# A change to a kernel

A Trainium2 kernel in raw Bass. Each change is traced through the code before it is run; then its result is given, and at the end why.

## The inputs

From the reference program:

~~~python
D_MODEL = 1024
BATCH = 1
SEQ = 256
DEPTH = 1
CHUNK = 64
CONV_K = 4
GDN_HEADS = D_MODEL // 128
GDN_DK = 128
GDN_DV = 128
GDN_QK = GDN_HEADS * GDN_DK
GDN_V = GDN_HEADS * GDN_DV
GDN_CONV_CH = 2 * GDN_QK + GDN_V
SSD_P = 64
SSD_HEADS = D_MODEL // SSD_P
SSD_G = 2
SSD_N = 128
SSD_INNER = SSD_HEADS * SSD_P
SSD_BC = SSD_G * SSD_N
SSD_CONV_CH = SSD_INNER + 2 * SSD_BC
MIX_WIDTH = GDN_V + SSD_INNER
IN_WIDTH = GDN_CONV_CH + GDN_V + 2 * GDN_HEADS + SSD_INNER + SSD_CONV_CH + SSD_HEADS
N_EXPERTS = 32
TOP_K = 4
D_FF = D_MODEL
SWIGLU_ALPHA = 1.702
SWIGLU_LIMIT = 7.0
EXPERT_BLOCK = 128
EPS = 1e-6
_first_inputs = first_inputs
_narrow_inputs = first_inputs
NSA_HEADS = 8
NSA_KV_GROUPS = 2
NSA_HEADS_PER_GROUP = NSA_HEADS // NSA_KV_GROUPS
NSA_HEAD_DIM = 64
CMP_BLOCK = 32
CMP_STRIDE = 16
CMP_RATIO = CMP_BLOCK // CMP_STRIDE
CMP_HIDDEN = 256
SLC_BLOCK = 64
SLC_TOPK = 16
WINDOW = 512
Q_BLOCK = 128
GLA_HEADS = 4
GLA_KEY_DIM = 64
GLA_VAL_DIM = 128
GLA_RANK = 16
def setup_inputs(seed=0):
    out = dict(first_inputs(seed))
    for name, value in second_inputs(seed + 1).items():
        if name != "x":
            out[name + "_2"] = value
    return out
def setup_inputs(seed=0):
    import zlib
    import numpy as np
    out = dict(_drawn_inputs(seed))
    spreads = {}
    factors = {'ssd_d': 8.0,
     'g_mix_2': 8.0,
     'cmp_pos_k_2': 38.218,
     'cmp_w1_k_2': 4.803,
     'cmp_b1_k_2': 64.0,
     'cmp_w2_k_2': 4.559,
     'cmp_b2_k_2': 64.0,
     'cmp_pos_v_2': 33.275,
     'cmp_b1_v_2': 33.64,
     'cmp_b2_v_2': 33.611,
     'gla_b_a_2': 8.0,
     'gla_norm_g_2': 8.0,
     'g_ffn_2': 5.455,
     'b_grp_2': 64.0,
     'b_exp_2': 24.296,
     'g_final_2': 8.287}
    for name, (base, spread) in spreads.items():
        noise = np.random.default_rng([zlib.crc32(name.encode()), seed]).standard_normal(out[name].shape)
        drawn = base * np.exp(spread * noise) if base else spread * noise
        out[name] = jnp.asarray(drawn.astype(out[name].dtype))
    for name, factor in factors.items():
        out[name] = (out[name] * factor).astype(out[name].dtype)
    return out
~~~

## The kernel

This version passes the check below. Parts that the changes do not touch are left out, as marked.

~~~python
import concourse.bass as bass
from concourse import mybir
from contextlib import ExitStack
import math
F32 = mybir.dt.float32
I32 = mybir.dt.int32
ALU = mybir.AluOpType
ACT = mybir.ActivationFunctionType
X_AXIS = mybir.AxisListType.X
P = 128
D = 1024
T = 2
KD = D // P
# ... lines 14 to 29 left out
def program(nc, a, out):
    V, A, G, M = nc.vector, nc.scalar, nc.gpsimd, nc.tensor
# ... lines 32 to 67 left out
    ps = ctx.enter_context(nc.psum_tensor("ps", [P, 8, 512], F32))
# ... lines 69 to 89 left out
        return c_g(ins)
    def bcast(ap, n):
        return ap.unsqueeze(len(ap.shape)).to_broadcast(list(ap.shape) + [n])
    def rep(ap, n):
        return ap.unsqueeze(1).to_broadcast([ap.shape[0], n] + list(ap.shape[1:]))
    def row_everywhere(ap):
        return ap.partition_broadcast(P)
    eps_t, eps128_t = small[:, 510:511], small[:, 511:512]
    def cols(w, c0, n=512):
        return w[:, c0:c0 + n].rearrange("(k p) n -> p k n", p=P)
    def slot(s, k=KD, n=512):
        v = ring[:, s, 0:k * n]
        return v.rearrange("p (k n) -> p k n", k=k)
    class Ring:
        def __init__(self, name):
            self.full = [sem(f"{name}_slot{s}_full") for s in range(SLOTS)]
            self.chunks, self.newest, self.sent, self.used = [], {}, 0, 0
        def add(self, src, shape, released, s):
            before = self.newest.get(s)
            arrivals = 32 if isinstance(src, list) else 16
            if before is not None:
                arrivals += self.chunks[before][4]
            self.newest[s] = len(self.chunks)
            self.chunks.append((src, shape, released, s, arrivals, before))
        def last_uses(self):
            return [(s, *self.chunks[n][2]) for s, n in sorted(self.newest.items(), key=lambda item: item[1])]
        def load(self, sp, upto):
            while self.sent < min(upto, len(self.chunks)):
                src, (k, w), _, s, _, before = self.chunks[self.sent]
                if before is not None:
                    sp.wait_ge(*self.chunks[before][2])
                if isinstance(src, list):
                    for i in range(2):
                        sp.dma_start(slot(s, k, w)[64 * i:64 * i + 64], src[i]).then_inc(self.full[s], 16)
                else:
                    sp.dma_start(slot(s, k, w), src).then_inc(self.full[s], 16)
                self.sent += 1
        def take(self, pe):
            _, (k, w), _, s, arrivals, _ = self.chunks[self.used]
            pe.wait_ge(self.full[s], arrivals)
            self.used += 1
            return slot(s, k, w)
    w_in, ada_w = a["w_in"][0], a["ada_w"][0]
    ra = Ring("pre1")
    s_ada = sem("ada_chunk_multiplied")
    s_unit = sem("ssd_projection_ready")
    s_gunit = sem("gdn_projection_ready")
    for j in range(4):
        ra.add(cols(ada_w, 512 * j), (KD, 512), (s_ada, j + 1), j)
    for j in range(3):
        ra.add(cols(w_in, C_XBC + 512 * j), (KD, 512), (s_unit, 4 * j + 4), (4, 5, 0)[j])
    for j in range(2):
        ra.add(cols(w_in, C_SZ + 512 * j), (KD, 512), (s_unit, 12 + 2 * j + 2), 1 + j)
    for j in range(6):
        ra.add(cols(w_in, 512 * j), (KD, 512), (s_gunit, 4 * j + 4), j % 3)
    for j in range(2):
        ra.add(cols(w_in, C_GZ + 512 * j), (KD, 512), (s_gunit, 24 + 2 * j + 2), j)
    s_wout = sem("w_out_chunk_multiplied")
    def add_late(j, s):
        ra.add(cols(ada_w, 512 * j), (KD, 512), (s_ada, j + 1), s)
# ... lines 150 to 163 stand in the diff
    xbcT = ar(14336, 12, T * P)
    convw = sb("convw", [P, 36 * 4 + 12 + 8])
    heads = small[:, 0:64]
    wsm = ar(6144, KD, 32)
    rowsA, rowsB = ar(17408, P), ar(17536, P)
    cond = sb("cond", [P, KD, 32])
    mod_part = ar(18688, 512)
    abias = ar(19456, 2 * D)
    n1g = ar(21504, D)
    modA, modB = ar(22528, D), ar(23552, D)
    hn = ar(2048, T, D)
    ss = small[:, 64:66]
    rstd = small[:, 66:68]
    s_const = sem("constants_ready")
    s_rows = sem("parameter_rows_loaded")
    s_small = sem("small_parameters_loaded")
    s_x = sem("x_loaded")
    s_rowsT = sem("parameter_rows_transposed")
    s_cb = sem("condition_ready")
    s_cz = sem("condition_columns_cleared")
    s_part = sem("modulation_sums_taken")
    s_comb = sem("modulation_chunk_ready")
    s_ss = sem("squares_summed")
    s_h = sem("normed_ready")
    s_hT = sem("normed_transposed")
    s_hTt = sem("normed_transposed_taken")
    def modulation_sums(pe, cond, bank):
        w = ra.take(pe)
        for r in range(2):
            for g in range(4):
                last = M.matmul(ps[32 * g:32 * g + 32, bank, :], cond[:, 2 * g + r, :], w[:, 2 * g + r, :],
                                start=(r == 0), stop=(r == 1))
        last.then_inc(s_ada, 1)
    with nc.Block() as block:
        @block.sync
        def _(sp):
            sp.dma_start(rowsA[0:96, :], a["gdn_conv_w"][0].rearrange("k (c p) -> (k c) p", p=P)).then_inc(s_rows, 16)
            sp.dma_start(rowsB[0:48, :], a["ssd_conv_w"][0].rearrange("k (c p) -> (k c) p", p=P)).then_inc(s_rows, 16)
            sp.dma_start(rowsB[48:60, :], a["ssd_conv_b"][0].rearrange("(c p) -> c p", p=P)).then_inc(s_rows, 16)
            sp.dma_start(rowsB[60:68, :], a["c"][0].rearrange("(c p) -> c p", p=P)).then_inc(s_rows, 16)
            sp.dma_start(x_res, a["x"][0].rearrange("(t p) d -> p t d", p=P)).then_inc(s_x, 16)
            ra.load(sp, 2)
            at = 0
            for name, n in (("gdn_dt_bias", 8), ("ssd_dt_bias", 16), ("gdn_a_log", 8), ("ssd_a_log", 16), ("ssd_d", 16)):
                sp.dma_start(heads[:, at:at + n], row_everywhere(a[name][0])).then_inc(s_small, 16)
                at += n
            sp.dma_start(abias, row_everywhere(a["ada_b"][0][0:2 * D])).then_inc(s_small, 16)
            sp.dma_start(n1g, row_everywhere(a["norm1_g"][0])).then_inc(s_small, 16)
            sp.dma_start(wsm[:, :, 0:16], cols(w_in, C_BA, 16)).then_inc(s_small, 16)
            sp.dma_start(wsm[:, :, 16:32], cols(w_in, C_DT, 16)).then_inc(s_small, 16)
            ra.load(sp, 9)
        @block.gpsimd
        def _(pool):
            gg(G.memset(ident[:, :], 0.0))
            G.memset(cond[:, :, :], 0.0).then_inc(s_cz, 1)
            gg(G.memset(tri_le[:, :], 1.0))
            gg(G.memset(tri_lt[:, :], 1.0))
            gg(G.memset(ones[:, :], 1.0))
            gg(G.memset(eps_t, EPS))
            gg(G.memset(eps128_t, EPS * P))
# ... lines 224 to 230 left out
        def _(pe):
# ... lines 232 to 236 left out
            for j in range(4):
                modulation_sums(pe, cond, 4 + j % 2)
                pe.wait_ge(s_part, j + 1)
# ... lines 240 to 247 left out
        def _(act):
# ... lines 249 to 258 left out
            for j in range(4):
                act.wait_ge(s_ada, j + 1)
                if j:
                    act.wait_ge(s_comb, j)
                A.activation(mod_part, ps[:, 4 + j % 2, :], ACT.Copy).then_inc(s_part, 1)
# ... lines 264 to 309 left out
    with nc.Block() as block:
        @block.sync
        def _(sp):
            ra.load(sp, 12)
# ... lines 314 to 330 left out
        def _(pe):
            for j in range(3):
                w = ra.take(pe)
# ... lines 334 to 341 left out
            for n in range(2):
                w = ra.take(pe)
# ... lines 344 to 426 left out
    with nc.Block() as block:
        @block.sync
        def _(sp):
            sp.dma_start(sng, row_everywhere(a["ssd_norm_g"][0])).then_inc(s_p3, 16)
            ra.load(sp, 17)
# ... lines 432 to 440 left out
        def _(pe):
            def toks(t):
                return slice(t * P, (t + 1) * P)
# ... lines 444 to 472 left out
            def group_products(t):
                for g in range(2):
                    M.matmul(ps[:, 5, g * P:(g + 1) * P], xbcT[:, 8 + g, toks(t)], xbcT[:, 10 + g, toks(t)])
                for g in range(2):
                    last = M.transpose(ps[:, 5, (2 + g) * P:(3 + g) * P], xbcT[:, 8 + g, toks(t)], ident[:, :])
                last.then_inc(s_tr, 1)
            def value_transposes(t):
                pe.wait_ge(s_dx, 3 * t + 3)
                for k in range(KD):
                    last = M.transpose(ps[:, 6 + k // 4, (k % 4) * P:(k % 4 + 1) * P], xbcT[:, k, toks(t)], ident[:, :])
                last.then_inc(s_xtr, 1)
            def products(t):
# ... lines 485 to 487 left out
                for g in range(2):
                    if t == 0:
                        last = M.matmul(ps[:, 4 + g, :], b_tok[:, g, :], xde[:, g * 512:(g + 1) * 512])
                    else:
                        last = M.matmul(ps[:, 4 + g, :], xbcT[:, 10 + g, toks(t)], state[:, g, :])
                last.then_inc(s_y3, 1)
            for u in range(24):
                if u % 4 == 0:
                    w = ra.take(pe)
# ... lines 497 to 510 left out
            for n in range(2):
                w = ra.take(pe)
                for t in range(T):
                    for k in range(KD):
                        last = M.matmul(ps[:, 4 + 2 * n + t, :], hT[:, k, toks(t)], w[:, k, :],
# ... lines 516 to 652 left out
    mixT = ar(6144, 16, T * P)
# ... lines 654 to 702 left out
    s_mixg = sem("gdn_mixed_ready")
    s_modt = sem("late_modulation_taken")
    s_mT = sem("mixed_transposed")
    s_mTt = sem("mixed_transposed_taken")
    s_wev = sem("w_out_part_taken")
# ... lines 708 to 748 left out
    def dispatch_tables(dve, rank_bank):
        for t in range(T):
            vv(V.scalar_tensor_tensor(tmpe, ps[:, rank_bank, 32 * t:32 * t + 32], 1.0, sel[:, t, :], ALU.add, ALU.mult))
            for b in range(MAXP):
                vv(V.tensor_scalar(slot_of[:, t, b * NE:(b + 1) * NE], tmpe, -1.0 - b * CAP, None, ALU.add))
                if b:
                    vv(V.tensor_copy(gate_of[:, t, b * NE:(b + 1) * NE], gate_of[:, t, 0:NE]))
            vv(V.memset(slot_of[:, t, NI - 2:NI], -1.0))
            vv(V.memset(gate_of[:, t, NI - 2:NI], 0.0))
        vv(V.tensor_reduce(cmax[:, 0:1], ps[:, rank_bank, 64:96], X_AXIS, ALU.max))
        vv(V.tensor_scalar(cmax[:, 1:2], cmax[:, 0:1], float(CAP), 1.0, ALU.is_gt, ALU.add))
        for b in range(2, MAXP):
            vv(V.scalar_tensor_tensor(cmax[:, 1:2], cmax[:, 0:1], float(b * CAP), cmax[:, 1:2], ALU.is_gt, ALU.add))
        return V.tensor_copy(passes[0:1, 0:1], cmax[0:1, 1:2])
    def rank_matmuls(rank_bank):
        M.matmul(ps[:, rank_bank, 0:32], tri_lt[:, :], sel[:, 0, :])
        M.matmul(ps[:, rank_bank, 32:64], tri_lt[:, :], sel[:, 1, :], start=True, stop=False)
        M.matmul(ps[:, rank_bank, 32:64], ones[:, :], sel[:, 0, :], start=False, stop=True)
        return M.matmul(ps[:, rank_bank, 64:96], ones[:, :], selsum)
    class ExpertLoads:
        def __init__(self, name, chunks, per_done):
            self.name, self.chunks, self.per_done = name, chunks, per_done
            self.steps = SLOTS // per_done
            self.full = [sem(f"{name}_slot{s}_full") for s in range(SLOTS)]
            self.s_done = sem(f"{name}_slots_multiplied")
        def load_first(self, sp, slots):
            for s, freed, count in slots:
                if freed is not None:
                    sp.wait_ge(freed, count)
                src, k, w = self.chunks(0)[s]
                sp.dma_start(slot(s, k, w), src).then_inc(self.full[s], 16)
        def load_rest(self, sp, items):
            n = sp.value_load(passes[0:1, 0:1], min_val=1, max_val=MAXP)
            def load(item, base):
                for s, (src, k, w) in enumerate(self.chunks(item)):
                    sp.wait_ge(self.s_done, base * self.steps + s // self.per_done + 1)
                    sp.dma_start(slot(s, k, w), src).then_inc(self.full[s], 16)
            with sp.Fori(0, items - 1) as q:
                load(q + 1, q)
            with sp.If(n > 1):
                with sp.Fori(0, n - 1) as p:
                    load(0, p * items + items - 1)
                    with sp.Fori(0, items - 1) as q:
                        load(q + 1, p * items + items + q)
        def arrived(self, pe, s, i, k=KD, w=512):
            pe.wait_ge(self.full[s], i * 16 + 16)
            return slot(s, k, w)
    halves = [slice(CAP * j, CAP * (j + 1)) for j in range(2)]
    def by_stripe(v):
        return v.rearrange("p (k q) -> p q k", k=KD)
    def one(w, e):
        return w[e] if isinstance(e, int) else w[bass.ds(e, 1)].rearrange("o r c -> (o r) c")
    w_gu, w_dn, b_gu = a["moe_w_gu"][0], a["moe_w_down"][0], a["moe_b_gu"][0]
    def gate_up_down(e):
        gu = one(w_gu, e).rearrange("(p k) n -> p k n", k=KD)
        dn = one(w_dn, e)
        return ([(gu[:, 2 * j:2 * j + 2, :], 2, 2048) for j in range(4)]
                + [(dn[512 * j:512 * j + 512, :].rearrange("(p k) n -> p k n", k=4), 4, 1024) for j in range(2)])
    loads1 = ExpertLoads("experts1", gate_up_down, 1)
    bdn = ar(17408, D)
    bias_all = ar(5120, 512)
# ... lines 810 to 818 stand in the diff
        return ps[:, b, :].rearrange("p (h m) -> p h m", h=4)
    with nc.Block() as block:
        @block.sync
        def _(sp):
            sp.dma_start(gng, row_everywhere(a["gdn_norm_g"][0])).then_inc(s_gn, 16)
            ra.load(sp, 20)
            sp.dma_start(mods.rearrange("p a b -> p (a b)"), row_everywhere(a["ada_b"][0][2 * D:6 * D])).then_inc(s_p6, 16)
            sp.dma_start(rb, row_everywhere(a["router_b"][0])).then_inc(s_n2, 16)
            sp.wait_ge(s_grow, 1)
            sp.dma_start(n2g, row_everywhere(a["norm2_g"][0])).then_inc(s_n2, 16)
            sp.wait_ge(s_vT, 2)
            sp.dma_start(rw, a["router_w"][0].rearrange("(p k) e -> p k e", p=P)).then_inc(s_n2, 16)
            ra.load(sp, len(ra.chunks))
            sp.wait_ge(s_mT, 2)
            for g in range(4):
# ... lines 834 to 840 stand in the diff
                pool.wait_ge(s_L, t + 1)
                G.tensor_tensor(LM[t], Lm[t], rep(masks[:, 0, :], GH), ALU.mult).then_inc(s_lm, 1)
            for i, (lv, t, g) in enumerate(STEPS):
                if lv == NL - 1:
                    break
                if lv == 1:
                    pool.wait_ge(s_xi, t + 1)
                else:
                    pool.wait_ge(s_q1, i - 3)
                G.tensor_tensor(LM[t][:, 4 * g:4 * g + 4, :], Lm[t][:, 4 * g:4 * g + 4, :],
                                rep(masks[:, lv, :], 4), ALU.mult).then_inc(s_lm, 1)
                if i in (3, 7):
                    pool.wait_ge(s_qk, i // 4 + 1)
                    G.tensor_tensor(qkd[i // 4], qkd[i // 4], rep(tri_le[:, :], GH), ALU.mult).then_inc(s_qm, 1)
                if i in (11, 15):
                    tz = i // 4 - 2
                    pool.wait_ge(s_gn, 16)
                    zz = mix[:, tz, 0:D].rearrange("p (h m) -> p h m", h=GH)
                    G.tensor_tensor(zz, zz, rep(gng, GH), ALU.mult).then_inc(s_zg, 1)
            G.iota(iota_row[:, :, :], pattern=[[0, 2], [1, CAP]], base=0, channel_multiplier=0,
                   allow_small_or_imprecise_dtypes=True)
        @block.tensor
        def _(pe):
            def toks(t):
                return slice(t * P, (t + 1) * P)
            def decay_rows(t, b):
                for h in range(GH):
                    last = M.matmul(cell(b, h), gbc[t][:, h, :], tri_le[:, :], start=(h % 4 == 0), stop=False, skip_group_check=True)
                return last
            def decay_columns(t, b):
                for g in range(2):
                    last = M.matmul(ps[:, b + g, :], tri_le[:, :], bcast(dec[:, t, 4 * g:4 * g + 4], P), start=False, stop=True,
                                    skip_group_check=True)
                last.then_inc(s_grow, 1)
            def per_head(b, fn):
                for h in range(GH):
                    lhsT, rhs = fn(h)
                    last = M.matmul(cell(b, h), lhsT, rhs)
                return last
            def transpose_heads(b, c0, t):
                for h in range(GH):
                    last = M.transpose(cell(b, h), qkvT[:, c0 + h, toks(t)], ident[:, :])
                return last
            def transpose_inverse(b, t):
                pe.wait_ge(s_xi, t + 1)
                for h in range(GH):
                    last = M.transpose(cell(b, h), Xi[t][:, h, :], ident[:, :])
                last.then_inc(s_xt, 1)
            for t in range(T):
                M.matmul(ps[:, 7, 16 * t:16 * t + 8], tri_le[:, :], dec[:, t, 0:8])
                last = M.matmul(ps[:, 7, 16 * t + 8:16 * t + 16], ones[:, :], dec[:, t, 0:8])
            last.then_inc(s_gam, 1)
            pe.wait_ge(s_gbc, 1)
            decay_rows(0, 0)
            decay_columns(0, 0)
            per_head(2, lambda h: (qkvT[:, 8 + h, toks(0)], qkvT[:, 8 + h, toks(0)])).then_inc(s_gkk, 1)
            pe.wait_ge(s_gx, 1)
            transpose_heads(6, 8, 0).then_inc(s_kT, 1)
            per_head(4, lambda h: (qkvT[:, 8 + h, toks(0)], qkvT[:, h, toks(0)])).then_inc(s_gqk, 1)
            pe.wait_ge(s_ab, 1)
            transpose_heads(0, 16, 0).then_inc(s_vT, 1)
# ... lines 902 to 906 left out
            pe.wait_ge(s_qk, 1)
            per_head(4, lambda h: (qkvT[:, 8 + h, toks(1)], qkvT[:, 8 + h, toks(1)])).then_inc(s_gkk, 1)
            pe.wait_ge(s_Ut, 1)
            transpose_heads(0, 16, 1).then_inc(s_vT, 1)
            pe.wait_ge(s_ab, 2)
            transpose_heads(2, 8, 1).then_inc(s_kT, 1)
            pe.wait_ge(s_kxt, 1)
            transpose_inverse(6, 0)
            pe.wait_ge(s_yt, 1)
            per_head(6, lambda h: (qkvT[:, 8 + h, toks(1)], qkvT[:, h, toks(1)])).then_inc(s_gqk, 1)
            pe.wait_ge(s_L, 2)
            transpose_inverse(4, 1)
            HB = P // 2
            def first_product(i):
                lv, t, g = STEPS[i]
                if i < 4:
                    pe.wait_ge(s_yt, t + 1)
                else:
                    pe.wait_ge(s_upd, i - 3)
                if lv < NL - 1:
                    pe.wait_ge(s_lm, 3 + i)
                if i >= 2:
                    pe.wait_ge(s_q1t, i - 1)
                if i < 2:
                    pe.wait_ge(s_Ut, 2)
                for h in range(4 * g, 4 * g + 4):
                    if lv < NL - 1:
                        last = M.matmul(ps[:, i % 2, (h % 4) * P:(h % 4 + 1) * P], LM[t][:, h, :], Yi[t][:, h, :])
                    else:
                        last = M.matmul(ps[0:HB, i % 2, (h % 4) * HB:(h % 4 + 1) * HB], Lm[t][HB:P, h, 0:HB], Yi[t][HB:P, h, HB:P])
                last.then_inc(s_q1, 1)
            def corrections(i):
                lv, t, g = STEPS[i]
                pe.wait_ge(s_q1t, i + 1)
                if i >= 2:
                    pe.wait_ge(s_upd, i - 1)
                else:
                    pe.wait_ge(s_kxt, 2)
                    pe.wait_ge(s_yt, 2)
                for h in range(4 * g, 4 * g + 4):
                    if lv < NL - 1:
                        last = M.matmul(ps[:, 2 + i % 2, (h % 4) * P:(h % 4 + 1) * P], Xi[t][:, h, :], Q1[t][:, h, :])
                    else:
                        last = M.matmul(ps[0:HB, 2 + i % 2, (h % 4) * HB:(h % 4 + 1) * HB], Xi[t][0:HB, h, 0:HB], Q1[t][0:HB, h, 0:HB])
                if lv < NL - 1:
                    for h in range(4 * g, 4 * g + 4):
                        last = M.matmul(ps[:, 4 + i % 2, (h % 4) * P:(h % 4 + 1) * P], Q1[t][:, h, :], Xi[t][:, h, :])
                last.then_inc(s_dd, 1)
            chunk = {}
            def beside(piece):
                kind, j = piece[0], piece[1]
                if kind == "mt":
                    if j == 0:
                        pe.wait_ge(s_qk, 2)
                    else:
                        pe.wait_ge(s_part, 6)
                        pe.wait_ge(s_modt, 2)
                    for k in range(KD):
                        last = M.transpose(ps[:, 6 + k // 4, (k % 4) * P:(k % 4 + 1) * P], mix[:, j, D + k * P:D + (k + 1) * P], ident[:, :])
                    last.then_inc(s_mT, 1)
# ... lines 967 to 993 stand in the diff
                    first_product(i + 1)
                corrections(i)
                for piece in BESIDE.get(i, ()):
                    beside(piece)
            pe.wait_ge(s_upd, NSTEP - 2)
            per_head(0, lambda h: (Yi[0][:, h, :], Ug[0][:, h, :])).then_inc(s_u0, 1)
            pe.wait_ge(s_upd, NSTEP)
            per_head(4, lambda h: (kx[1][:, h, :], Yi[1][:, h, :])).then_inc(s_u1, 1)
            per_head(2, lambda h: (Yi[1][:, h, :], Ug[1][:, h, :])).then_inc(s_u1, 1)
            pe.wait_ge(s_u0t, 2)
            pe.wait_ge(s_modt, 8)
            pe.wait_ge(s_part, 12)
            per_head(6, lambda h: (kx[0][:, h, :], Ug[0][:, h, :])).then_inc(s_st, 1)
            pe.wait_ge(s_qm, 2)
            per_head(0, lambda h: (qkd[0][:, h, :], Ug[0][:, h, :])).then_inc(s_o, 1)
# ... lines 1009 to 1014 stand in the diff
                last = M.matmul(cell(2, h), qkd[1][:, h, :], Ug[1][:, h, :], start=False, stop=True)
            last.then_inc(s_o, 1)
            def mixed_transposes(t):
                pe.wait_ge(s_mixg, t + 1)
                if t:
                    pe.wait_ge(s_mTt, 3)
                for k in range(KD):
                    last = M.transpose(ps[:, 6 + k // 4, (k % 4) * P:(k % 4 + 1) * P], mix[:, t, k * P:(k + 1) * P], ident[:, :])
                last.then_inc(s_mT, 1)
            def project(n, t):
# ... lines 1025 to 1030 stand in the diff
                chunk[n] = ra.take(pe)
                project(n, 0)
            mixed_transposes(1)
            pe.wait_ge(s_mTt, 4)
            for n in range(2):
                project(n, 1)
            for t in range(T):
                pe.wait_ge(s_h2, t + 1)
                for k in range(KD):
                    last = M.transpose(ps[:, (2, 6)[t] + k // 4, (k % 4) * P:(k % 4 + 1) * P],
                                       h2[:, t, k * P:(k + 1) * P], ident[:, :])
                last.then_inc(s_h2T, 1)
            pe.wait_ge(s_n2, 48)
            for t in range(T):
                pe.wait_ge(s_h2Tt, 2 * t + 2)
                for k in range(KD):
                    last = M.matmul(ps[:, 0, 32 * t:32 * t + 32], h2T[:, k, toks(t)], rw[:, k, :],
                                    start=(k == 0), stop=(k == KD - 1))
            last.then_inc(s_lg, 1)
            pe.wait_ge(s_sel, 1)
            rank_matmuls(1).then_inc(s_rk, 1)
        @block.scalar
        def _(act):
            for t in range(T):
                A.activation(gbc[t], bcast(dec[:, t, 0:8], P), ACT.Copy, scale=-1.0).then_inc(s_gbc, 1)
            act.wait_ge(s_gx, 1)
            A.activation(eg, gam, ACT.Exp).then_inc(s_ge, 1)
            A.activation(gdk, gdk, ACT.Exp).then_inc(s_ge, 1)
            act.wait_ge(s_grow, 1)
            A.activation(Q1[0], banks(0, 2, GH, P), ACT.Abs).then_inc(s_ab, 1)
            act.wait_ge(s_ab, 1)
            A.activation(Q1[0], Q1[0], ACT.Exp, scale=-1.0).then_inc(s_E, 1)
            act.wait_ge(s_gr1, 1)
            A.activation(qdT, banks(2, 2, GH, P), ACT.Exp, scale=-1.0).then_inc(s_qd, 1)
            act.wait_ge(s_grow, 2)
            A.activation(Q1[1], banks(2, 2, GH, P), ACT.Abs).then_inc(s_ab, 1)
            act.wait_ge(s_ab, 2)
            A.activation(Q1[1], Q1[1], ACT.Exp, scale=-1.0).then_inc(s_E, 1)
            act.wait_ge(s_xt, 1)
            A.activation(Yi[0], banks(6, 2, GH, P), ACT.Copy).then_inc(s_yt, 1)
            act.wait_ge(s_xt, 2)
            A.activation(Yi[1], banks(4, 2, GH, P), ACT.Copy).then_inc(s_yt, 1)
            def take_product(i):
                lv, t, g = STEPS[i]
                act.wait_ge(s_q1, i + 1)
                if i in (0, 2):
                    act.wait_ge(s_qk, t + 1)
                if lv < NL - 1:
                    A.activation(Q1[t][:, 4 * g:4 * g + 4, :], four(i % 2), ACT.Copy).then_inc(s_q1t, 1)
                else:
                    A.activation(Q1[t][0:P // 2, 4 * g:4 * g + 4, 0:P // 2],
                                 ps[0:P // 2, i % 2, 0:2 * P].rearrange("p (h m) -> p h m", h=4), ACT.Copy).then_inc(s_q1t, 1)
            def take_mixed(n, t, half):
                act.wait_ge(s_mT, n)
                A.activation(mixT[:, 8 * half:8 * half + 8, t * P:(t + 1) * P], banks(6, 2, KD, P), ACT.Copy).then_inc(s_mTt, 1)
            take_product(0)
            for i in range(NSTEP):
                if i + 1 < NSTEP:
                    take_product(i + 1)
                for piece in BESIDE.get(i, ()):
                    if piece[0] == "mt":
                        if piece[1] == 0:
                            act.wait_ge(s_vT, 2)
                        take_mixed(piece[1] + 1, piece[1], 1)
                    elif piece[0] == "sum":
                        j = piece[1]
                        act.wait_ge(s_ada, j + 1)
                        act.wait_ge(s_comb, j - 1)
                        A.activation(mod_parts[j % 2], ps[:, 6, :], ACT.Copy).then_inc(s_part, 1)
# ... lines 1100 to 1104 left out
            A.activation(stg, banks(6, 2, GH, P), ACT.Copy).then_inc(s_gst, 1)
            for t in range(T):
                act.wait_ge(s_o, t + 1)
                A.activation(LM[t], banks(2 * t, 2, GH, P), ACT.Square).then_inc(s_osq, 1)
                act.wait_ge(s_oss, t + 1)
                A.activation(oss[:, t, :], oss[:, t, :], ACT.Sqrt, bias=eps_t, scale=1.0 / P).then_inc(s_or, 1)
                take_mixed(3 + t, t, 0)
            for t in range(T):
                act.wait_ge(s_res, 2 * t + 2)
                A.activation(h2[:, t, :], x_res[:, t, :], ACT.Square, accum_out=ss2[:, t:t + 1]).then_inc(s_ss2, 1)
                act.wait_ge(s_ss2, t + 1)
                A.activation(ss2[:, t:t + 1], ss2[:, t:t + 1], ACT.Sqrt, bias=eps_t, scale=1.0 / D).then_inc(s_rt2, 1)
            for t in range(T):
                act.wait_ge(s_h2T, t + 1)
                for k2 in range(2):
                    A.activation(h2T[:, 4 * k2:4 * k2 + 4, t * P:(t + 1) * P], four((2, 6)[t] + k2), ACT.Copy).then_inc(s_h2Tt, 1)
            act.wait_ge(s_nm, 1)
            for t in range(T):
                A.activation(gate_of[:, t, 0:NE], lg[:, t, :], ACT.Exp, bias=nm[:, t:t + 1]).then_inc(s_el, 1)
        @block.vector
        def _(dve):
            def lower(t, b):
                dve.wait_ge(s_E, t + 1)
                dve.wait_ge(s_gkk, t + 1)
                for h in range(GH):
                    last = V.scalar_tensor_tensor(Lm[t][:, h, :], cell(b, h), beta[:, t, h:h + 1], Q1[t][:, h, :], ALU.mult, ALU.mult)
                last.then_inc(s_L, 1)
            def start_inverse(t):
                dve.wait_ge(s_lm, t + 1)
                V.tensor_tensor(Xi[t], rep(ident[:, :], GH), LM[t], ALU.subtract).then_inc(s_xi, 1)
            def values(t, b):
                dve.wait_ge(s_vT, t + 1)
                V.tensor_tensor(Ug[t], banks(b, 2, GH, P), bcast(beta[:, t, :], P), ALU.mult).then_inc(s_Ut, 1)
            def queries(t, b):
                dve.wait_ge(s_gqk, t + 1)
                V.tensor_tensor(qkd[t], banks(b, 2, GH, P), Q1[t], ALU.mult).then_inc(s_qk, 1)
            dve.wait_ge(s_gam, 1)
            sums = ps[:, 7, 0:32].rearrange("p (t a h) -> p t a h", t=T, a=2)
            vv(V.tensor_copy(gam, sums[:, :, 0, :]))
            V.tensor_tensor(gdk, sums[:, :, 1, :], gam, ALU.subtract).then_inc(s_gx, 1)
            lower(0, 2)
            dve.wait_ge(s_kT, 1)
            dve.wait_ge(s_ge, 2)
            V.tensor_tensor(kx[0], banks(6, 2, GH, P), bcast(gdk[:, 0, :], P), ALU.mult).then_inc(s_kxt, 1)
            vv(V.tensor_tensor(beg, beta[:, 1, :], eg[:, 1, :], ALU.mult))
            queries(0, 4)
            values(0, 0)
            start_inverse(0)
            lower(1, 4)
            dve.wait_ge(s_kT, 2)
            V.tensor_tensor(kx[1], banks(2, 2, GH, P), bcast(beg, P), ALU.mult).then_inc(s_kxt, 1)
            values(1, 0)
            start_inverse(1)
            queries(1, 6)
            dve.wait_ge(s_qd, 1)
            vv(V.tensor_tensor(qdT, qdT, qkvT[:, 0:8, P:2 * P], ALU.mult))
            def take_part(n, t, b, done):
                dve.wait_ge(s_wout, done)
                at = slice(512 * n, 512 * n + 512)
                vv(V.tensor_tensor(wo_t, ps[:, b, :], mods[:, 0, at], ALU.mult))
                return V.tensor_tensor(x_res[:, t, at], x_res[:, t, at], wo_t, ALU.add)
# ... lines 1166 to 1172 stand in the diff
                if lv < NL - 1:
                    vv(V.tensor_tensor(x, x, four(4 + i % 2), ALU.subtract))
                    V.tensor_tensor(y, y, four(2 + i % 2), ALU.subtract).then_inc(s_upd, 1)
                else:
                    corner = Yi[t][0:HB, 4 * g:4 * g + 4, HB:P]
                    V.tensor_tensor(corner, corner, ps[0:HB, 2 + i % 2, 0:2 * P].rearrange("p (h m) -> p h m", h=4),
                                    ALU.subtract).then_inc(s_upd, 1)
                for piece in BESIDE.get(i, ()):
                    if piece[0] == "spread":
                        j = piece[1]
                        dve.wait_ge(s_comb, j + 1)
                        m, half = divmod(j - 4, 2)
                        part = mods[:, m, 512 * half:512 * half + 512]
                        V.tensor_tensor(part, part, ps[:, 7, :], ALU.add).then_inc(s_modt, 1)
                        if j == 5:
                            dve.wait_ge(s_modt, 2)
                        if j == 9:
# ... lines 1190 to 1199 stand in the diff
            V.tensor_copy(Ug[1], banks(2, 2, GH, P)).then_inc(s_u1t, 1)
            def squares(t):
                dve.wait_ge(s_osq, t + 1)
                V.tensor_reduce(oss[:, t, :], LM[t], X_AXIS, ALU.add).then_inc(s_oss, 1)
            def gated(t, b):
                dve.wait_ge(s_or, t + 1)
                vv(V.reciprocal(oss[:, t, :], oss[:, t, :]))
                vv(V.tensor_tensor(LM[t], banks(b, 2, GH, P), bcast(oss[:, t, :], P), ALU.mult))
                dve.wait_ge(s_zg, t + 1)
                zz = mix[:, t, 0:D].rearrange("p (h m) -> p h m", h=GH)
                V.tensor_tensor(zz, zz, LM[t], ALU.mult).then_inc(s_mixg, 1)
            squares(0)
# ... lines 1212 to 1219 stand in the diff
                    take_part(n, t, 4 * t + n, 5 + 2 * t + n).then_inc(s_res, 1)
                    dve.wait_ge(s_res, 2 * t + n + 1)
            for t in range(T):
                dve.wait_ge(s_rt2, t + 1)
                vv(V.reciprocal(ss2[:, t:t + 1], ss2[:, t:t + 1]))
                vv(V.scalar_tensor_tensor(h2w[t], x_res[:, t, :], ss2[:, t:t + 1], mods[:, 2, :], ALU.mult, ALU.mult))
                V.tensor_tensor(by_stripe(h2[:, t, :]), h2w[t].rearrange("p (q k) -> p q k", k=KD),
                                mods[:, 1, :].rearrange("p (q k) -> p q k", k=KD), ALU.add).then_inc(s_h2, 1)
            dve.wait_ge(s_lg, 1)
            vv(V.tensor_tensor(lg, ps[:, 0, 0:64].rearrange("p (t e) -> p t e", t=T), rep(rb, T), ALU.add))
            for t in range(T):
                select_top(dve, lg[:, t, :], 4, m8[:, t, :], sel[:, t, :], tmpe, s1)
            vv(V.tensor_tensor(selsum, sel[:, 0, :], sel[:, 1, :], ALU.add))
            V.tensor_scalar(nm, m8[:, :, 0], -1.0, None, ALU.mult).then_inc(s_nm, 1)
            dve.wait_ge(s_nm, 1)
            V.tensor_copy(gs, nm).then_inc(s_sel, 1)
            dve.wait_ge(s_el, 2)
            vv(V.tensor_tensor(gate_of[:, :, 0:NE], gate_of[:, :, 0:NE], sel, ALU.mult))
            vv(V.tensor_reduce(gs, gate_of[:, :, 0:NE], X_AXIS, ALU.add))
            vv(V.reciprocal(gs, gs))
            vv(V.tensor_tensor(gate_of[:, :, 0:NE], gate_of[:, :, 0:NE], bcast(gs, NE), ALU.mult))
            dve.wait_ge(s_rk, 1)
            vv(dispatch_tables(dve, 1))
    def experts(loads, x_tok, acc_start):
        KH = 4
        NP = NE // 2
        UN = 4
        xgT = (ar(7168, KD, P), ar(8192, KD, P))
        tg, tu, sg, y = ar(9216, 512), ar(9728, 512), ar(10240, 512), ar(10752, 512)
        yT, y2 = ar(11264, KH, P), ar(11776, 512)
        onehot, gated, GT = ar(12800, T, P), ar(13056, T, P), ar(13312, T, P)
        bsel = ar(5632, 4, CAP)
        pick, quarter = ar(4096, 36), ar(4136, 4)
        name, s_done = loads.name, loads.s_done
        s_one = sem(f"{name}_onehot_ready")
        s_gat = sem(f"{name}_gated_ready")
        s_bs = sem(f"{name}_bias_selector_ready")
        s_xg = sem(f"{name}_gathered")
        s_xgt = sem(f"{name}_gathered_taken")
        s_g = sem(f"{name}_gate_clamped")
        s_sig = sem(f"{name}_sigmoid_ready")
        s_v = sem(f"{name}_up_steps")
        s_y = sem(f"{name}_hidden_ready")
        s_yT = sem(f"{name}_hidden_transposed")
        s_yTt = sem(f"{name}_hidden_transposed_taken")
        s_GT = sem(f"{name}_gated_transposed")
        s_GTt = sem(f"{name}_gated_transposed_taken")
        s_y2 = sem(f"{name}_result_taken")
        with nc.Block() as block:
            @block.sync
            def _(sp):
                loads.load_rest(sp, NE)
            @block.tensor
            def _(pe):
                def gather_half(half, bank):
                    for k4 in range(4):
                        k = 4 * half + k4
                        for t in range(T):
                            last = M.matmul(ps[:, bank, k4 * P:(k4 + 1) * P], x_tok[:, t, k * P:(k + 1) * P],
                                            onehot[:, t, :], start=(t == 0), stop=(t == T - 1))
# ... lines 1280 to 1427 left out
    experts(loads1, h2, start_acc)
# ... lines 1429 to 1554 left out
    with nc.Block() as block:
# ... lines 1556 to 1596 left out
        def _(pe):
# ... lines 1598 to 1661 left out
            for u in range(FIRST):
                j, t = divmod(u, 2)
                if t == 0:
                    w = rb2.take(pe)
# ... lines 1666 to 1680 left out
            w = rb2.take(pe)
# ... lines 1682 to 1684 left out
            for kv in range(2):
                wc = rb2.take(pe)
# ... lines 1687 to 1704 left out
            w = rb2.take(pe)
# ... lines 1706 to 1714 left out
            for n in range(NU):
# ... lines 1716 to 1720 left out
                if len(fill) == 2:
                    j, t = fill[0]
                    if t == 0:
                        w = rb2.take(pe)
# ... lines 1725 to 1732 left out
                if t == 0:
                    w = rb2.take(pe)
# ... lines 1735 to 2151 left out
    with nc.Block() as block:
        @block.sync
        def _(sp):
# ... lines 2155 to 2159 left out
            loads2.load_first(sp, [(4, None, 0), (5, None, 0)] + rb2.last_uses())
        @block.tensor
        def _(pe):
# ... lines 2163 to 2167 left out
            for i, branch in enumerate((oT_nsa, oT_gla)):
                w = rb2.take(pe)
# ... lines 2170 to 2183 left out
            for n in range(2):
                w = rb2.take(pe)
# ... lines 2186 to 2450 left out
~~~

## The check

Each version is built for the chip and then run in the instruction-level simulator with its race detector on. The run must end, and the outputs must be finite and agree with the reference within bounds. A version can fail by a data race, a semaphore race, a deadlock, NaN or inf, wrong values, a read of memory that it has not written, or a refusal by the build. The simulator fills memory that was never written with NaN and refuses most reads of bytes that still belong to an earlier tile. The race detector takes semaphore waits and drains, with what follows from them, as order. Queue order serves between TensorE's matmuls and transposes, except in the row-tile case below; on another engine it does not order a compute instruction's write after an earlier compute instruction's read, whatever the distance. It also counts as data races, when nothing orders them, two engines on one PSUM bank and 32-partition quadrant, reads included; two matmuls from different row tiles of one tiling mode into one bank and quadrant; and two Pool instructions in which different Q7 cores both read or both write the same 16 partitions, the cores being counted from each operand's start partition. A wait on an engine's compute instruction covers its earlier compute instructions. Most reads of SBUF or PSUM bytes last written under another tensor's name are refused, padding included.

## Change 1, to the kernel above

~~~diff
--- before.py
+++ after.py
@@ -150,14 +150,10 @@
     def add_out(k, n, released, s):
         ra.add(a["w_out"][0][1024 * k:1024 * k + 1024, 512 * n:512 * n + 512]
                .rearrange("(k p) n -> p k n", p=P), (KD, 512), (s_wout, released), s)
-    add_late(4, 2)
-    add_late(5, 0)
+    for j in range(4, 12):
+        add_late(j, (j - 2) % 3)
     add_out(1, 0, 2, 1)
-    add_late(6, 2)
-    add_late(7, 0)
-    add_out(1, 1, 4, 1)
-    for j in range(8, 12):
-        add_late(j, (j - 6) % 3)
+    add_out(1, 1, 4, 2)
     add_out(0, 0, 7, 0)
     add_out(0, 1, 8, 1)
     hT = ar(12288, KD, T * P)
@@ -810,9 +806,8 @@
     STEPS = [(lv, t, g) for lv in range(1, NL) for t in range(T) for g in range(2)]
     NSTEP = len(STEPS)
     BESIDE = {0: [("mt", 0)], 1: [("sum", 4)], 2: [("spread", 4), ("sum", 5)], 3: [("spread", 5)], 4: [("mt", 1)],
-              5: [("out", 0, 0)], 7: [("out", 0, 1)], 8: [("sum", 6)], 9: [("spread", 6), ("sum", 7)], 10: [("spread", 7)],
-              11: [("out", 1, 0)], 13: [("out", 1, 1)], 14: [("sum", 8)], 15: [("spread", 8), ("sum", 9)], 16: [("spread", 9)],
-              17: [("sum", 10)], 18: [("spread", 10), ("sum", 11)], 19: [("spread", 11)]}
+              6: [("sum", 6)], 7: [("spread", 6), ("sum", 7)], 8: [("spread", 7)], 10: [("sum", 8)], 11: [("spread", 8), ("sum", 9)],
+              12: [("spread", 9)], 14: [("sum", 10)], 15: [("spread", 10), ("sum", 11)], 16: [("spread", 11)]}
     def cell(b, h):
         return ps[:, b + h // 4, (h % 4) * P:(h % 4 + 1) * P]
     def four(b):
@@ -834,7 +829,7 @@
                 sp.dma_start(bias_all[32 * g:32 * g + 32, :], b_gu[:, 512 * g:512 * g + 512]).then_inc(s_bgu, 16)
             sp.wait_ge(s_o, 1)
             sp.dma_start(bdn[0:NE, :], a["moe_b_down"][0]).then_inc(s_bdn, 16)
-            loads1.load_first(sp, [(2, s_ada, 12), (3, s_mixg, 2), (4, s_mixg, 2), (5, s_mixg, 2), (0, s_wout, 7), (1, s_wout, 8)])
+            loads1.load_first(sp, [(2, s_wout, 4), (3, s_mixg, 2), (4, s_mixg, 2), (5, s_mixg, 2), (0, s_wout, 7), (1, s_wout, 8)])
         @block.gpsimd
         def _(pool):
             for t in range(T):
@@ -967,27 +962,18 @@
                 elif kind == "sum":
                     pe.wait_ge(s_mTt, 1 if j < 6 else 2)
                     pe.wait_ge(s_part, j)
-                    if j >= 6:
-                        pe.wait_ge(s_wev, 1 if j < 8 else 3)
                     modulation_sums(pe, cond, 6)
                 elif kind == "spread":
                     pe.wait_ge(s_part, j + 1)
                     if j > 4:
                         pe.wait_ge(s_modt, j - 4)
-                    if j >= 6:
-                        pe.wait_ge(s_wev, 2 if j < 8 else 4)
                     M.matmul(ps[:, 7, :], ones[:, :], mod_parts[j % 2]).then_inc(s_comb, 1)
-                else:
-                    n, t = j, piece[2]
-                    if t == 0:
-                        chunk[n] = ra.take(pe)
-                    pe.wait_ge(s_mTt, 2)
-                    if n:
-                        pe.wait_ge(s_part, 8)
-                        pe.wait_ge(s_modt, 4)
-                    for k in range(KD):
-                        last = M.matmul(ps[:, 6 + t, :], mixT[:, 8 + k, toks(t)], chunk[n][:, k, :], start=(k == 0), stop=(k == KD - 1))
-                    last.then_inc(s_wout, 1)
+            def project_ssd(n, t):
+                if t == 0:
+                    chunk[n] = ra.take(pe)
+                for k in range(KD):
+                    last = M.matmul(ps[:, 6 + t, :], mixT[:, 8 + k, toks(t)], chunk[n][:, k, :], start=(k == 0), stop=(k == KD - 1))
+                last.then_inc(s_wout, 1)
             first_product(0)
             for i in range(NSTEP):
                 if i + 1 < NSTEP:
@@ -1009,6 +995,8 @@
             pe.wait_ge(s_gst, 1)
             pe.wait_ge(s_wt, 1)
             per_head(4, lambda h: (wTg[:, h, :], stg[:, h, :])).then_inc(s_ws, 1)
+            for t in range(T):
+                project_ssd(0, t)
             pe.wait_ge(s_u, 1)
             for h in range(GH):
                 M.matmul(cell(2, h), qdT[:, h, :], stg[:, h, :], start=True, stop=False)
@@ -1025,6 +1013,10 @@
                 for k in range(KD):
                     last = M.matmul(ps[:, 4 * t + n, :], mixT[:, k, toks(t)], chunk[n][:, k, :], start=(k == 0), stop=(k == KD - 1))
                 last.then_inc(s_wout, 1)
+            for t in range(T):
+                pe.wait_ge(s_wev, 1 + t)
+                project_ssd(1, t)
+            pe.wait_ge(s_wev, 4)
             mixed_transposes(0)
             pe.wait_ge(s_mTt, 3)
             for n in range(2):
@@ -1166,7 +1158,6 @@
             dve.wait_ge(s_yt, 2)
             dve.wait_ge(s_p6, 16)
             HB = P // 2
-            outs = 0
             for i, (lv, t, g) in enumerate(STEPS):
                 dve.wait_ge(s_dd, i + 1)
                 y, x = Yi[t][:, 4 * g:4 * g + 4, :], Xi[t][:, 4 * g:4 * g + 4, :]
@@ -1190,10 +1181,6 @@
                             dve.wait_ge(s_modt, 6)
                             dve.wait_ge(s_n2, 48)
                             vv(V.scalar_tensor_tensor(mods[:, 2, :], mods[:, 2, :], 1.0, n2g, ALU.add, ALU.mult))
-                    if piece[0] == "out":
-                        outs += 1
-                        take_part(piece[1], piece[2], 6 + piece[2], outs).then_inc(s_wev, 1)
-                        dve.wait_ge(s_wev, outs)
             dve.wait_ge(s_u0, 1)
             V.tensor_copy(Ug[0][:, 4:8, :], four(1)).then_inc(s_u0t, 1)
             dve.wait_ge(s_u1, 2)
@@ -1212,8 +1199,14 @@
             dve.wait_ge(s_ws, 1)
             dve.wait_ge(s_u1t, 1)
             V.tensor_tensor(Ug[1], Ug[1], banks(4, 2, GH, P), ALU.subtract).then_inc(s_u, 1)
+            def take_ssd(n):
+                for t in range(T):
+                    take_part(n, t, 6 + t, 2 * n + t + 1).then_inc(s_wev, 1)
+                    dve.wait_ge(s_wev, 2 * n + t + 1)
+            take_ssd(0)
             gated(0, 0)
             squares(1)
+            take_ssd(1)
             gated(1, 2)
             for t in range(T):
                 for n in range(2):
~~~

### Trace

1. The hunks in order.
 - Ring: late chunks j=4..11 are now added in one run on slots (j-2)%3, then `add_out(1,0)` on slot 1, `add_out(1,1)` moved to slot 2, and `add_out(0,0)`, `add_out(0,1)` unchanged on 0 and 1.
 - `BESIDE`: the "out" pieces go; sums and spreads 6..11 move to steps 6..16.
 - `load_first`: slot 2 is gated on `(s_wout, 4)`, before on `(s_ada, 12)`.
 - PE `beside`: the `s_wev` waits on sums and spreads go; the "out" branch becomes `project_ssd` into banks 6 and 7.
 - PE: `project_ssd(0, t)` is added after `s_ws`.
 - PE: `project_ssd(1, t)` behind `s_wev` 1 and 2, then `pe.wait_ge(s_wev, 4)`, all before `mixed_transposes(0)`.
 - DVE: the `outs` counter and the "out" branch go.
 - DVE: `take_ssd(0)` before `gated(0, 0)`, `take_ssd(1)` after `squares(1)`.

2. Ring slots. Indices 0..16 are unchanged, ending with slot 2 at index 14, slot 0 at 15, slot 1 at 16. Index 17 (j=4) takes slot 2, 18 (j=5) slot 0, 19 (j=6) slot 1; `ra.load(sp, 20)` sends these after s_gunit 24, 26 and 28. Index 20 (j=7, slot 2) waits on `s_ada` 5, which is j=4's use. Index 22 (j=9, slot 1) waits on 7. The last ones: out(1,0), slot 1, waits on `s_ada` 10, the use of j=9; out(1,1), slot 2, on 11, the use of j=10; out(0,0), slot 0, on 12, the use of j=11; out(0,1), slot 1, on `s_wout` 2. Each names the slot's actual last reader.

3. Does PE take in the ring's order? Sums 4..11 come in rising j, then `project_ssd(0,0)`, `project_ssd(1,0)`, `project(0,0)`, `project(1,0)`: indices 25, 26, 27, 28. `chunk[n]` is overwritten only after both tokens of the earlier use. `s_wout` counts 1,2 for ssd 0; 3,4 for ssd 1; 5,6 for `project(n,0)`; 7,8 for `project(n,1)`. So slot 2 freed at 4, slot 0 at 7 and slot 1 at 8 are right, and `take_part(n, t, 4 * t + n, 5 + 2 * t + n)` still matches.

4. Can the SP queue block itself? The remaining ring loads now end behind `s_wout` 2, which delays `sp.wait_ge(s_mT, 2)` and the bias loads. The `router_w` load, which completes `s_n2` to 48, is issued before that, so the DVE wait at `j == 9` is met. out(0,1) itself needs only `project_ssd(0,1)`, which needs chunk 25, already sent. The SP order closes.

5. Sums and spreads without the `s_wev` waits. Sum 6 at step 6 writes bank 6 after `s_mTt` 2 (ACT has taken "mt" 1) and `s_part` 6. Spread 6 at step 7 writes bank 7 after `s_part` 7 and `s_modt` 2; sum 6 earlier on PE already waited for `s_mTt` 2. A middle trip, spread 8 at step 11: `s_part` 9 and `s_modt` 4, where DVE gave 4 at step 8. The last, spread 11 at step 16: `s_part` 12, `s_modt` 7. ACT's sum j waits on `s_comb` j-1, which covers spread j-2, the last reader of `mod_parts[j % 2]`. No "out" product uses banks 6 and 7 in the loop any more, so the removed waits guarded nothing left.

6. `project_ssd(0, t)` into banks 6 and 7. Before it PE wrote those banks with `per_head(6, ...)` for `s_st`, and ACT reads them in `A.activation(stg, banks(6, 2, GH, P), ...)`, incrementing `s_gst`. PE waits on `s_gst` 1 before the `s_ws` product, hence before the new matmuls. The operand `mixT[:, 8 + k, ...]` was filled by ACT under `s_mTt` 1 and 2, covered since sum 6. Bank and operand are ordered.

7. `take_ssd(0)` on DVE. It waits on `s_wout` 1 and 2, issued by PE before `pe.wait_ge(s_u, 1)`; DVE increments `s_u` just before it. It reads banks 6 and 7 while PE writes banks 2 and 3. `s_wev` reaches 2. PE's `project_ssd(1, 0)` waits on 1 and `project_ssd(1, 1)` on 2, so each bank is read before it is overwritten. `wo_t` is defined in lines left out, so its aliasing is not settled by the printed lines.

8. Now the tail, with PE's new `pe.wait_ge(s_wev, 4)`. Counts 3 and 4 come only from `take_ssd(1)`. DVE's order is `take_ssd(0)`, `gated(0, 0)`, `squares(1)`, `take_ssd(1)`, `gated(1, 2)`. Question: can `squares(1)` finish before PE goes on to `mixed_transposes(0)`? It begins with `dve.wait_ge(s_osq, 2)`. `s_osq` is incremented by ACT's `A.activation(LM[t], banks(2 * t, 2, GH, P), ACT.Square)`, so 2 needs the t=1 trip.

9. ACT by hand. Trip t=0: wait `s_o` 1, Square (`s_osq` 1), wait `s_oss` 1, Sqrt (`s_or` 1), then, inside the same loop body, `take_mixed(3 + t, t, 0)`, which is `act.wait_ge(s_mT, 3)`. Only afterwards does trip t=1 wait on `s_o` 2 and issue the Square that makes `s_osq` 2. The Trainium skill's PSUM page states that ScalarE and VectorE queues are strict FIFO, so ACT cannot pass that wait.

10. Who brings `s_mT` to 3? "mt" 0 gives 1, "mt" 1 gives 2, and `mixed_transposes(0)` gives 3. On PE that call stands after `pe.wait_ge(s_wev, 4)`. So PE waits for `s_wev` 4 from DVE's `take_ssd(1)`; DVE stands in `squares(1)` for `s_osq` 2 from ACT; ACT stands in `take_mixed(3, 0, 0)` for `s_mT` 3 from PE. At that point `s_wev` is 2, `s_osq` is 1, `s_mT` is 2. The cycle is closed and does not depend on timing.

11. Did the earlier order have the same ring of waits? There `mixed_transposes(0)` needed only `s_mixg` 1, given by `gated(0, 0)` ahead of `squares(1)`, so ACT's `s_mT` 3 arrived and t=1 followed. The new `s_wev` 4 in front, with `take_ssd(1)` behind `squares(1)`, makes the loop.

12. Weighing. Ring, counts, banks 6 and 7 and the spread waits hold. The three-engine cycle among `s_wev` 4, `s_osq` 2 and `s_mT` 3 is met on every schedule. The unseen address of `wo_t` is at most a possible fault. The forecast is that the kernel stops for ever in this block.

Verdict before the run: it deadlocks (chance of passing: 3 in 100).

### Result

The version deadlocked.

~~~text
DeadlockException: Deadlock detected!
simulate(): machine quiescent with 20 timeline(s) still parked — deadlock:
  core 0 I-1551: parked on SemWait { wait: SyncWait { sync_type: semaphore, id: 198, ant_name: Some("gdn_mixed_ready"), wait_mode: sem_ge_imm, wait_value: Some(2), wait_reg: None }, receive_overhead_ns: 0 }
  core 0 I-2365: parked on SemWait { wait: SyncWait { sync_type: semaphore, id: 202, ant_name: Some("w_out_part_taken"), wait_mode: sem_ge_imm, wait_value: Some(4), wait_reg: None }, receive_overhead_ns: 12 }
  core 0 I-2573: parked on SemWait { wait: SyncWait { sync_type: semaphore, id: 200, ant_name: Some("mixed_transposed"), wait_mode: sem_ge_imm, wait_value: Some(3), wait_reg: None }, receive_overhead_ns: 8 }
[cut]
~~~

## Trying a fix

Step 10 found it: the message parks PE on w_out_part_taken 4 and ACT on mixed_transposed 3. gdn_mixed_ready 2 is SP's `load_first`, a victim; the message is cut before DVE's `s_osq` 2. `take_ssd(1)` must precede `squares(1)`, which keeps PE's bank guard.

~~~diff
--- before.py
+++ after.py
@@ -1206,6 +1206,6 @@
             take_ssd(0)
             gated(0, 0)
+            take_ssd(1)
             squares(1)
-            take_ssd(1)
             gated(1, 2)
             for t in range(T):
~~~

`take_ssd(1)` now needs `s_wout` 3 and 4, which PE gives after `s_wev` 1 and 2. `s_wev` 4 and `s_mixg` 1 then release `mixed_transposes(0)`, ACT passes `s_mT` 3, and `s_osq` 2 follows. Counts and bank order stay. The remaining risk is memory placed in left-out lines: `wo_t` and the upper half of `mixT` are used later than before and may share bytes with late tiles such as `stg`. Chance of passing: 77 in 100.

The patched version passed the check.

The run confirms that the new order clears the deadlock and shows no byte clash at `wo_t` or `mixT`. Of the tiles named in the try, only `wo_t` and `stg` are placed in left-out lines; `mixT = ar(6144, 16, T * P)` is printed. The patched version was not run on a chip. The patch cures the fault: `take_ssd(1)` no longer stands behind the wait for `s_osq` 2. "`take_ssd(1)` must precede `squares(1)`" is too strong: deferring ACT's `take_mixed(3, 0, 0)` until after the t=1 Square would also break the ring.

## Why change 1 failed

A wait is met only if the awaited increment can be reached without passing what the wait holds back, and everything queued earlier on the incrementing engine counts as part of the way. That follows from the code's waits and the in-order queues that the Trainium skill's PSUM page gives. Before the change, the "out" pieces ended inside the step loop, so this tail had no such wait. A chip would hang too, since the cycle lies in the program's semaphores; not run there.

The trace in hindsight. Steps 8, 9 and 10 decided it, and they hold. Step 7 left open where `wo_t` lies, and step 12 called it a possible fault; the patched version uses `wo_t` in the same calls, and its pass shows no fault from it. Step 11's comparison with the earlier order also holds, and it pointed at the pair of calls that the patch swaps.

To carry over. When a change adds a wait or moves an awaited increment, follow that increment back through everything queued before it on its own engine, and on through the engines that those waits depend on, and check that nothing on the way needs what the wait holds back.
